# A change to a kernel

A Trainium2 kernel in Tile for eight cores. Each change is traced through the code before it is run; then its result is given, and at the end why.

## The inputs

From the reference program:

~~~python
D_MODEL = 1024
BATCH = 1
SEQ = 256
DEPTH = 1
CHUNK = 64
HEAD_DIM = 64
FOX_HEADS = 8
HGRN_HEADS = 8
FOX_WIDTH = FOX_HEADS * HEAD_DIM
HGRN_WIDTH = HGRN_HEADS * HEAD_DIM
N_BRANCHES = 2
Q_BLOCK = 128
N_EXPERTS = 16
N_GROUPS = 4
EXPERTS_PER_GROUP = N_EXPERTS // N_GROUPS
TOP_K = 2
D_EXPERT = D_MODEL
MOE_BLOCK = 512
LN_EPS = 1e-5
RMS_EPS = 1e-6
MASK_VALUE = -1e30
ALPHA = (2 * DEPTH) ** 0.25
BETA = (8 * DEPTH) ** -0.25
IN_SIZES = (FOX_WIDTH, FOX_WIDTH, FOX_WIDTH, FOX_HEADS, HGRN_WIDTH, HGRN_WIDTH, HGRN_WIDTH, HGRN_WIDTH, N_BRANCHES * D_MODEL)
N_IN = sum(IN_SIZES)
VALUE_SLOTS = (2, 6)
FOX_F_SLOT = 3
kernel_name = 'hybrid_fox_hgrn2_grouped_moe_deepnorm'
_drawn_inputs = setup_float32
def setup_float32(seed: int = 0) -> dict:
    key = jax.random.key(0)
    ks = jax.random.split(key, 24)
    nrm = jax.random.normal
    f32 = jnp.float32
    col_scale = jnp.concatenate([jnp.full((s,), BETA if i in VALUE_SLOTS else 1.0, f32) for i, s in enumerate(IN_SIZES)])
    fox_f_off = sum(IN_SIZES[:FOX_F_SLOT])
    b_in = 0.02 * nrm(ks[4], (DEPTH, N_IN), f32)
    b_in = b_in.at[:, fox_f_off:fox_f_off + FOX_HEADS].add(jnp.linspace(1.0, 4.0, FOX_HEADS))
    return {
        'x': nrm(ks[0], (BATCH, SEQ, D_MODEL), f32),
        'ln_in_g': 1.0 + 0.02 * nrm(ks[1], (D_MODEL,), f32),
        'ln_in_b': 0.02 * nrm(ks[2], (D_MODEL,), f32),
        'w_in': nrm(ks[3], (DEPTH, D_MODEL, N_IN), f32) * D_MODEL ** -0.5 * col_scale,
        'b_in': b_in,
        'w_fox_branch': nrm(ks[5], (DEPTH, FOX_WIDTH, D_MODEL), f32) * FOX_WIDTH ** -0.5 * BETA,
        'hgrn_lb_logits': 0.1 * nrm(ks[6], (DEPTH, HGRN_WIDTH), f32),
        'hgrn_norm_g': 1.0 + 0.02 * nrm(ks[7], (DEPTH, HGRN_WIDTH), f32),
        'w_hgrn_branch': nrm(ks[8], (DEPTH, HGRN_WIDTH, D_MODEL), f32) * HGRN_WIDTH ** -0.5 * BETA,
        'w_mix_out': nrm(ks[9], (DEPTH, D_MODEL, D_MODEL), f32) * D_MODEL ** -0.5 * BETA,
        'b_mix_out': 0.02 * nrm(ks[10], (DEPTH, D_MODEL), f32),
        'ln1_g': 1.0 + 0.02 * nrm(ks[11], (DEPTH, D_MODEL), f32),
        'ln1_b': 0.02 * nrm(ks[12], (DEPTH, D_MODEL), f32),
        'router_w': nrm(ks[13], (D_MODEL, N_EXPERTS), f32) * D_MODEL ** -0.5,
        'router_b': 0.01 * nrm(ks[14], (N_EXPERTS,), f32),
        'expert_w1': nrm(ks[15], (DEPTH, N_EXPERTS, D_MODEL, D_EXPERT), f32) * D_MODEL ** -0.5,
        'expert_w3': nrm(ks[16], (DEPTH, N_EXPERTS, D_MODEL, D_EXPERT), f32) * D_MODEL ** -0.5 * BETA,
        'expert_w2': nrm(ks[17], (DEPTH, N_EXPERTS, D_EXPERT, D_MODEL), f32) * D_EXPERT ** -0.5 * BETA,
        'ln2_g': 1.0 + 0.02 * nrm(ks[18], (DEPTH, D_MODEL), f32),
        'ln2_b': 0.02 * nrm(ks[19], (DEPTH, D_MODEL), f32),
    }
def setup_float32(seed=0):
    import zlib
    import numpy as np
    out = dict(_drawn_inputs(seed))
    spreads = {}
    factors = {'hgrn_norm_g': 22.971,
     'ln2_g': 24.3,
     'ln2_b': 23.848,
     'b_mix_out': 2.724,
     'router_b': 2.692}
    for name, (base, spread) in spreads.items():
        noise = np.random.default_rng([zlib.crc32(name.encode()), seed]).standard_normal(out[name].shape)
        drawn = base * np.exp(spread * noise) if base else spread * noise
        out[name] = __import__('jax').numpy.asarray(drawn.astype(out[name].dtype))
    for name, factor in factors.items():
        out[name] = (out[name] * factor).astype(out[name].dtype)
    return out
def setup_inputs():
    return {k: jnp.asarray(v).astype(jnp.bfloat16) for k, v in setup_float32(0).items()}
~~~

## The kernel

This version passes the check below. Parts that the changes do not touch are left out, as marked.

~~~python
import ml_dtypes
import numpy as np
import concourse.bass as bass
from concourse import mybir
F32 = mybir.dt.float32
BF = mybir.dt.bfloat16
AF = mybir.ActivationFunctionType
OP = mybir.AluOpType
AX = mybir.AxisListType
GROUPS = [list(range(8))]
ALPHA = 2.0 ** 0.25
LN_EPS = 1e-5
RMS_EPS = 1e-6
CAP = 56
SL = 64
KORD = (0, 5, 1, 6, 2, 7, 3, 4)
WARM = 31
G1, G2, G3, G4 = 13, 19, 25, 26
PIECES = ((0, 512), (512, 768), (768, 1024))
ET = mybir.EngineType
LNEXP = "natural_log_exp_and_others"
ALL8 = ("core_a", "core_b", "hbm")
def input_shard_spec():
    return {
        "w_fox_branch": (None, None, ALL8),
        "w_hgrn_branch": (None, None, ALL8),
        "hgrn_norm_g": (None, ALL8),
        "w_mix_out": (None, ALL8, None),
        "expert_w1": (None, ALL8, None, None),
        "expert_w3": (None, ALL8, None, None),
        "expert_w2": (None, ALL8, None, None),
    }
def _consts():
# ... lines 34 to 46 left out
    C = np.concatenate([np.asarray(a, dtype=np.float64) for _, a in parts], 1).astype(np.uint8)
    off, o = {}, 0
    for k in ("U", "L4", "L5", "L6", "M70", "L0", "L1", "L2", "L3", "SU", "B64", "Q4", "SEL", "LM"):
        off[k] = o
        o += 64 if k == "SEL" else 448 if k == "LM" else 128
    off["end"] = o
    own = np.zeros((8, 128, 2, 32))
# ... lines 54 to 59 left out
def kernel(tc, ins, outs):
    nc = tc.nc
    out = outs[0]
    PS = bass.MemoryType.PSUM
# ... lines 64 to 66 left out
    NC = off["end"]
    V, S, T, G = nc.vector, nc.scalar, nc.tensor, nc.gpsimd
    with (
        tc.tile_pool(name="sb", bufs=1) as sb,
        tc.tile_pool(name="ps", bufs=8, space=PS) as psp,
        tc.manual_schedule(engines={ET.PE, ET.Activation, ET.DVE, ET.SP}),
    ):
        def bank(name, dt=F32):
            return psp.tile([128, 512 if dt == F32 else 1024], dt, name=name, tag="b")
        S.preload_act_table_set(LNEXP)
        x = ins["x"]
        xs = sb.tile([128, 2, 1024], BF, name="xs", tag="s_xs")
        nc.sync.dma_start(out=xs[:, 0, :], in_=x[0, 0:128, :])
        nc.scalar.dma_start(out=xs[:, 1, :], in_=x[0, 128:256, :])
        ident = sb.tile([128, 128], BF, name="ident")
        iod = sb.tile([128, 128], F32, name="iod")
        G.iota(iod[:], [[1, 128]], base=0, channel_multiplier=-1, allow_small_or_imprecise_dtypes=True)
        G.tensor_scalar(ident[:], iod[:], 0.0, None, OP.is_equal)
        lnrow = sb.tile([16, 128], BF, name="lnrow")
        G.dma_start(out=lnrow[0:8, :], in_=ins["ln_in_g"].rearrange("(a b) -> a b", b=128))
# ... lines 87 to 90 left out
        W = sb.tile([128, 8, 706], BF, name="W")
        bro = sb.tile([1, 706], BF, name="bro")
# ... lines 93 to 95 left out
        SEGS = ((2056, 2, 512, 64, 194), (1024, 1, 0, 64, 128), (1544, 2, 1536, 64, 322), (0, 2, 512, 64, 0), (3592, 2, 1024, 128, 450))
        wff = sb.tile([128, 8], BF, name="wff")
        wffa = sb.tile([128, 8, 8], BF, name="wffa")
        def wload(base, nseg, step, n, dst):
            wv = w_in[0].rearrange("(k p) n -> p k n", p=128)
            for s in range(nseg):
                nc.sync.dma_start(
                    out=W[:, :, dst + s * n : dst + (s + 1) * n],
                    in_=wv[:, :, bass.ds(spid * n + (base + s * step), n)],
                )
        def bload(base, nseg, step, n, dst):
            src = b_in[:, bass.ds(gpid * n + base, (nseg - 1) * step + n)]
            if nseg > 1:
                src = bass.AP(src.tensor, src.offset, [src.ap[0], [step, nseg], [1, n]])
                G.dma_start(out=bro[:, dst : dst + nseg * n].rearrange("p (s n) -> p s n", s=nseg), in_=src)
            else:
                G.dma_start(out=bro[:, dst : dst + n], in_=src)
        for i_, a in enumerate(SEGS[:4]):
# ... lines 114 to 121 left out
        ngrow = sb.tile([1, 64], BF, name="ngrow")
        G.dma_start(out=ngrow[:], in_=ins["hgrn_norm_g"][:, :])
        vrow = sb.tile([4, 7, 256], BF, name="vrow")
        VN = ("ln_in_g", "ln_in_b", "b_mix_out", "ln1_g", "ln1_b", "ln2_g", "ln2_b")
        for i_, n in enumerate(VN):
            v = ins[n]
            v = (v if len(v.shape) == 1 else v[0]).rearrange("(q c) -> q c", q=4)
            G.dma_start(out=vrow[:, i_, :], in_=v)
        cst8 = sb.tile([128, Cn.shape[1]], mybir.dt.uint8, name="cst8")
        nc.sync.dma_start(out=cst8[:], in_=c_dram[:, :])
        cst = sb.tile([128, NC], BF, name="cst")
        wload(*SEGS[4])
        own = sb.tile([128, 64], BF, name="own")
        nc.sync.dma_start(out=own[:], in_=o_dram[bass.ds(spid, 1), :, :].rearrange("o p f -> (o p) f"))
        WB = sb.tile([128, 8, 128], BF, name="WB")
        nc.sync.dma_start(out=WB[0:64], in_=ins["w_fox_branch"][0].rearrange("(c r) n -> c r n", r=8))
        nc.sync.dma_start(out=WB[64:128], in_=ins["w_hgrn_branch"][0].rearrange("(c r) n -> c r n", r=8))
        WM = sb.tile([128, 1024], BF, name="WM")
        nc.sync.dma_start(out=WM[:], in_=ins["w_mix_out"][0])
        RW = sb.tile([128, 4, 32], BF, name="RW")
        nc.sync.dma_start(out=RW[:], in_=ins["router_w"].rearrange("(q p j) e -> p q (j e)", q=4, j=2))
        rbrow = sb.tile([1, 16], BF, name="rbrow")
        nc.sync.dma_start(out=rbrow[:], in_=ins["router_b"].rearrange("(o e) -> o e", o=1))
        EW = {}
        chunks = []
        for nm in ("expert_w1", "expert_w3", "expert_w2"):
            EW[nm] = sb.tile([128, 2, 8, 1024], BF, name=nm)
        def wchunk(nm, e, k0, k1, c0, c1):
            src = ins[nm][0, e].rearrange("(k p) n -> p k n", p=128)
            ch = nc.sync.dma_start(out=EW[nm][:, e, k0:k1, c0:c1], in_=src[:, k0:k1, c0:c1])
            chunks.append(ch)
        plan = []
        for nm, e in (("expert_w1", 0), ("expert_w3", 0), ("expert_w1", 1), ("expert_w3", 1)):
            for k in range(8):
                plan.append((nm, e, k, k + 1, 0, 1024))
        for (c0, c1), ks in zip(PIECES, (((0, 4), (4, 8)), ((0, 8),), ((0, 4), (4, 6), (6, 7), (7, 8)))):
            for k, kn in ks:
                for e in range(2):
                    plan.append(("expert_w2", e, k, kn, c0, c1))
        def load_chunks(upto, *insts):
            first = len(chunks)
            for a in plan[first:upto]:
                wchunk(*a)
            for inst in insts if upto > first else ():
                tc.add_manual_dep(chunks[first].ins, inst.ins.name, mybir.DependencyInfo(mybir.DependencyClass.Sync, mybir.DependencyReason.DATA), reason="pace")
        load_chunks(G1)
        def cc(name, n=128):
            return cst[:, off[name] : off[name] + n]
        ones = sb.tile([128, 128], BF, name="ones")
        V.memset(ones[:], 1.0)
        negi = sb.tile([128, 128], BF, name="negi")
        G.tensor_scalar(negi[:], ident[:], -1e30, None, OP.mult)
        identf = sb.tile([128, 128], F32, name="identf")
        S.activation(out=identf[:], in_=ident[:], func=AF.Copy)
        a_hi = float(np.float32(ml_dtypes.bfloat16(ALPHA)))
        idal = sb.tile([128, 2, 128], BF, name="idal")
        S.activation(out=idal[:, 0, :], in_=ident[:], func=AF.Copy, scale=a_hi)
        S.activation(out=idal[:, 1, :], in_=ident[:], func=AF.Copy, scale=ALPHA - a_hi)
        eps_ln = sb.tile([128, 1], F32, name="eps_ln")
        V.memset(eps_ln[:], LN_EPS)
        eps_rms = sb.tile([128, 1], F32, name="eps_rms")
        V.memset(eps_rms[:], RMS_EPS)
        zero256 = sb.tile([128, 256], BF, name="zero256")
        V.memset(zero256[:], 0.0)
        one_c = sb.tile([128, 1], F32, name="one_c")
        V.memset(one_c[:], 1.0)
        ones256 = sb.tile([1, 256], BF, name="ones256")
        V.memset(ones256[:], 1.0)
        ones_f = sb.tile([1, 128], F32, name="ones_f")
        V.memset(ones_f[:], 1.0)
        eps_row = sb.tile([1, 2], F32, name="eps_row")
        V.memset(eps_row[:, 0:1], 0.0)
        V.memset(eps_row[:, 1:2], LN_EPS)
        code = cst8[:, off8["V"] : off8["V"] + 128]
        def level_half(j, h):
            m = 64 >> j
            return [ap.rearrange("p (n two m) -> p n two m", two=2, m=m)[:, :, h, :] for ap in (cc(f"L{j}"), code)]
# ... lines 199 to 207 left out
        tokc = sb.tile([128, 128], F32, name="tokc")
        iot = sb.tile([128, 128], F32, name="iot")
        G.iota(iot[:], [[1, 128]], base=256, channel_multiplier=0, allow_small_or_imprecise_dtypes=True)
        iom = sb.tile([128, SL], F32, name="iom")
        G.memset(iom[:, CAP:SL], -1.0)
        G.tensor_copy(iom[:, 0:CAP], iot[:, 0:CAP])
        def warm(n, wide=0):
            wp = bank("wp")
            for _ in range(wide):
                T.matmul(wp[:, 0:512].rearrange("p (a b) -> p a b", a=4), ones[:], ones[:].unsqueeze(1).broadcast_to([128, 4, 128]), start=True, stop=True)
            for _ in range(n - 4 * wide):
                T.matmul(wp[:, 0:128], ones[:], ones[:], start=True, stop=True)
        vpid = nc.vector.partition_id()
        lnp = bank("lnp", BF)
        lngb = sb.tile([128, 16], F32, name="lngb")
        xh = sb.tile([128, 2, 1024], BF, name="xh")
        warm(52, 6)
        T.transpose(lnp[:, 0:16], lnrow[:], ident[0:16, 0:16])
        ptk = [(bank(f"pt{kg}", BF), kg, n) for kg, n in ((0, 4), (4, 1), (5, 3))]
        pt = [b_[:, 256 * j : 256 * j + 256] for b_, _, n in ptk for j in range(n)]
        st = [sb.tile([128, 2, 6], F32, name=f"st{t}") for t in range(2)]
        mv = [sb.tile([128, 2], F32, name=f"mv{t}") for t in range(2)]
        rs = [sb.tile([128, 1], F32, name=f"rs{t}") for t in range(2)]
        def bn(t, j):
            V.bn_stats(out=st[t][:, j, :], in_=xs[:, t, 512 * j : 512 * j + 512])
        def rstd(t):
            V.bn_aggr(out=mv[t][:], in_=st[t][:].rearrange("p a b -> p (a b)"))
            S.activation(out=rs[t][:], in_=mv[t][:, 1:2], func=AF.Ln, bias=eps_ln[:], scale=1.0)
            S.activation(out=rs[t][:], in_=rs[t][:], func=AF.Exp, scale=-0.5)
        def normed(t):
            V.tensor_scalar(xh[:, t, :], xs[:, t, :], mv[t][:, 0:1], rs[t][:, 0:1], OP.subtract, OP.mult)
            for kk in range(8):
                T.transpose(pt[kk][:, 128 * t : 128 * t + 128], xh[:, t, 128 * kk : 128 * kk + 128], ident[:, 0:128])
            warm(8)
        bn(0, 0)
# ... lines 243 to 251 left out
        xT = sb.tile([128, 8, 256], BF, name="xT")
        for kk in KORD:
            src = pt[kk]
            if kk < 5:
                V.tensor_scalar(xT[:, kk, :], src, lngb[:, kk : kk + 1], lngb[:, 8 + kk : 9 + kk], OP.mult, OP.add)
            else:
                S.activation(out=xT[:, kk, :], in_=src, func=AF.Identity, bias=lngb[:, 8 + kk : 9 + kk], scale=lngb[:, kk : kk + 1])
        for j in (0, 1, 2, 3, 4, 5, 6):
# ... lines 260 to 269 left out
        DCOL = ((194, 256), (322, 192), (386, 384))
        def dmajor(qi, ks):
            c0, b0 = DCOL[qi]
            for k in ks:
                for h in range(2):
                    o = dm[qi][64 * h : 64 * h + 64, 0:128]
                    if k < 8:
                        T.matmul(o, W[:, k, c0 : c0 + 64], xT[:, k, 128 * h : 128 * h + 128], start=(k == KORD[0]), stop=False)
                    else:
                        T.matmul(o, bro[:, b0 : b0 + 64], ones[0:1, :], start=False, stop=True)
        for ks in (KORD[:4], KORD[4:]):
            for k in ks:
                for t in range(2):
                    T.matmul(tv[:, t, :], xT[:, k, 128 * t : 128 * t + 128], W[:, k, 128:322], start=(k == 0 and t == 0), stop=False)
            if 0 in ks:
                dmajor(0, ks)
        for t in range(2):
            T.matmul(tv[:, t, 0:64], ones[0:1, :], bro[:, 128:192], start=False, stop=False)
            T.matmul(tv[:, t, 64:66], ones[0:1, :], bro[:, 448:450], start=False, stop=False)
            T.matmul(tv[:, t, 66:194], ones[0:1, :], bro[:, 256:384], start=False, stop=(t == 1))
        dmajor(0, KORD[4:] + (8,))
        dmajor(1, KORD + (8,))
        qkp = bank("qkp")
        for k in range(8):
            T.matmul(qkp[:, 0:256], W[:, k, 0:128], xT[:, k, :], start=(k == 0), stop=False)
        T.matmul(qkp[:, 0:256], bro[:, 0:128], ones256[:], start=False, stop=True)
        za = sb.tile([128, 2, 66], F32, name="za")
        zr = sb.tile([128, 2, 66], F32, name="zr")
        sph = sb.tile([128, 2, 66], BF, name="sph")
        spl = sb.tile([128, 2, 66], BF, name="spl")
        xc = sb.tile([128, 3, 128], F32, name="xc")
        sg = sb.tile([128, 3, 128], F32, name="sg")
        kq = sb.tile([128, 3, 128], BF, name="kq")
        sgx = sb.tile([128, 2, 128], F32, name="sgx")
        vF = sb.tile([128, 2, 64], BF, name="vF")
        vH = sb.tile([128, 2, 64], BF, name="vH")
        S.activation(out=za[:], in_=tv[:, :, 64:130], func=AF.Abs)
        S.activation(out=za[:], in_=za[:], func=AF.Exp, scale=-1.0)
        S.activation(out=za[:], in_=za[:], func=AF.Ln, bias=one_c[:])
# ... lines 309 to 314 left out
        S.activation(out=sg[:, 0:2, :], in_=xc[:, 0:2, :], func=AF.Exp, scale=-1.0)
        S.activation(out=sg[:, 0:2, :], in_=sg[:, 0:2, :], func=AF.Ln, bias=one_c[:])
        S.activation(out=kq[:, 0, :], in_=sg[:, 0, :], func=AF.Exp, scale=-1.0)
        S.activation(out=sgx[:, 0, :], in_=sg[:, 1, :], func=AF.Exp, scale=-1.0)
        V.tensor_copy(vH[:], tv[:, :, 130:194])
        V.tensor_copy(vF[:], tv[:, :, 0:64])
        hgn = sb.tile([128, 128], F32, name="hgn")
        EA, EB = bank("EA"), bank("EB")
        for dst, cos in ((EA, (off["L0"], off["L0"])), (EB, (off["L4"], off["U"]))):
            for hl, sp_ in enumerate((sph, spl)):
                for h in range(2):
                    T.matmul(dst[64 * h : 64 * h + 64, :], sp_[:, h, 2:66], cst[:, cos[h] : cos[h] + 512], start=(hl == 0), stop=(hl == 1))
        ngp = bank("ngp")
        dm[2] = bank("dm2")
        spb = sb.tile([128, 4, 128], BF, name="spb")
        G.tensor_copy(spb[:, 0:2, :], sph[:, :, 0:1].broadcast_to([128, 2, 128]))
        G.tensor_copy(spb[:, 2:4, :], spl[:, :, 0:1].broadcast_to([128, 2, 128]))
        D = sb.tile([128, 8, 128], BF, name="D", tag="s_D")
        KD = sb.tile([128, 8, 128], BF, name="KD", tag="s_KD")
        QD = sb.tile([128, 8, 128], BF, name="QD", tag="s_QD")
        kx = sb.tile([128, 128], BF, name="kx")
        qT = sb.tile([64, 256], BF, name="qT")
        kT = sb.tile([64, 256], BF, name="kT")
        gg = sb.tile([128, 128], F32, name="gg")
        V.tensor_tensor(kq[:, 1, :], sgx[:, 0, :], dm[1][:, 0:128], OP.mult)
        S.activation(out=qT[:], in_=qkp[0:64, 0:256], func=AF.Copy, scale=0.125)
        for a, E_ in enumerate((EA, EB)):
            sl = slice(4 * a, 4 * a + 4)
            S.activation(out=D[:, sl, :], in_=E_[:].rearrange("p (a b) -> p a b", a=4), func=AF.Exp, scale=-1.0)
            if a:
                S.activation(out=kT[:], in_=qkp[64:128, 0:256], func=AF.Copy)
            V.tensor_tensor(KD[:, sl, :], D[:, sl, :], kq[:, 0:1, :].broadcast_to([128, 4, 128]), OP.mult)
            V.tensor_tensor(QD[:, sl, :], D[:, sl, :], kq[:, 1:2, :].broadcast_to([128, 4, 128]), OP.mult)
        V.tensor_copy(kx[64:128, :], KD[0:64, 7, :])
        def slot(h, j):
            return j if j < 4 else (j if h == 0 else j + 1)
        def right(ap, m):
            return ap.rearrange("p (n two m) -> p n two m", two=2, m=m)[:, :, 1, :]
        PT = [bank(f"PT{h}") for h in range(2)]
# ... lines 354 to 356 left out
        def gla_scores(j):
            m = 64 >> j
            for h in range(2):
                sl = slot(h, j)
                hp = slice(64 * h, 64 * h + 64)
                T.matmul(
                    PT[h][:, 64 * j : 64 * j + 64].rearrange("p (n m) -> p n m", m=m),
                    KD[hp, sl, :], right(QD[hp, sl, :], m), start=True, stop=True,
                )
        for qb in (1, 0):
            sc, n = scs[qb], 128 * (qb + 1)
            for t in range(qb + 1):
                for hl in range(2):
                    T.matmul(sc[:, 128 * t : 128 * t + 128], spb[:, 2 * hl + t, :], cc("U"), start=(qb == 1 and t == 0 and hl == 0), stop=False)
                    if t == 0 and qb == 1:
                        T.matmul(sc[:, 128:256], spb[:, 2 * hl + t, :], ones[:], start=False, stop=False)
            T.matmul(sc[:, n - 128 : n], negi[:], cc("SU"), start=False, stop=False)
        for qb in (1, 0):
            sc, n = scs[qb], 128 * (qb + 1)
            T.matmul(sc[:, 0:n], qT[:, 128 * qb : 128 * qb + 128], kT[:, 0:n], start=False, stop=(qb == 0))
        for h in range(2):
            hp = slice(64 * h, 64 * h + 64)
            T.matmul(PDs[h], kq[hp, 0, :], kq[hp, 1, :], start=True, stop=True)
        for j in range(4):
            gla_scores(j)
        for h in range(2):
            T.matmul(ngp[64 * h : 64 * h + 64, 0:1], ngrow[:, :], ones[0:1, 0:1], start=True, stop=True)
        dmajor(2, KORD + (8,))
        for j in range(4, 7):
            gla_scores(j)
        T.matmul(PD[:, 128:256], kx[64:128, :], QD[64:128, 4, :], start=True, stop=True)
        gp = bank("gp")
        def gates(gi, k0, k1):
            o = gp[:, 256 * gi : 256 * gi + 256]
            for k in range(k0, k1):
                if k < 8:
                    T.matmul(o, W[:, k, 450 + 128 * gi : 578 + 128 * gi], xT[:, k, :], start=(k == 0), stop=False)
                else:
                    T.matmul(o, bro[:, 450 + 128 * gi : 578 + 128 * gi], ones256[:], start=False, stop=True)
        AT = sb.tile([128, 2, 448], BF, name="AT")
        AD = sb.tile([128, 3, 128], BF, name="AD")
# ... lines 398 to 401 left out
        nm = [sb.tile([128, 1], F32, name=f"nm{qb}") for qb in range(2)]
        sm = [sb.tile([128, 1], F32, name=f"sm{qb}") for qb in range(2)]
        pe = [sb.tile([128, 128 * (qb + 1)], F32, name=f"pe{qb}") for qb in range(2)]
        pb = [sb.tile([128, 128 * (qb + 1)], BF, name=f"pb{qb}") for qb in range(2)]
        pT = [sb.tile([128, 128 * (qb + 1)], BF, name=f"pT{qb}") for qb in range(2)]
        def gla_out(h):
            o = oTp[64 * h : 64 * h + 64, 0:128]
            T.matmul(o, vH[:, h, :], AD[:, h, :], start=True, stop=False)
            if h == 1:
                T.matmul(o, vH[:, 0, :], AD[:, 2, :], start=False, stop=False)
            for j in range(7):
                m = 64 >> j
                T.matmul(
                    right(o, m), vH[:, h, :], AT[:, h, 64 * j : 64 * j + 64].rearrange("p (n m) -> p n m", m=m),
                    start=False, stop=(j == 6),
                )
        def fox_max(qb):
            V.tensor_reduce(nm[qb][:], scs[qb], AX.X, OP.max, negate=True)
            S.activation(out=pe[qb][:], in_=scs[qb], func=AF.Exp, bias=nm[qb][:], scale=1.0, accum_out=sm[qb][:])
        def fox_norm(qb):
            V.reciprocal(sm[qb][:], sm[qb][:])
            (V, G)[qb].tensor_scalar(pb[qb][:], pe[qb][:], sm[qb][:, 0:1], None, OP.mult)
        def fox_trans(qb):
            for kb in range(qb + 1):
                T.transpose(ptps[qb][:, 128 * kb : 128 * kb + 128], pb[qb][:, 128 * kb : 128 * kb + 128], ident[:, 0:128])
            S.activation(out=pT[qb][:], in_=ptps[qb], func=AF.Copy)
        sq = sb.tile([128, 128], BF, name="sq")
        og = sb.tile([128, 128], F32, name="og")
        rr = sb.tile([128, 128], F32, name="rr")
        oF = bank("oF")[0:64, 0:256]
        fox_max(1)
        ng = sb.tile([128, 1], F32, name="ng")
        V.tensor_copy(ng[:], ngp[:, 0:1])
        V.tensor_scalar(xc[:, 2, :], dm[2][:, 0:128], -40.0, None, OP.max)
        S.activation(out=sg[:, 2, :], in_=xc[:, 2, :], func=AF.Exp, scale=-1.0)
        S.activation(out=sg[:, 2, :], in_=sg[:, 2, :], func=AF.Ln, bias=one_c[:])
        S.activation(out=sgx[:, 1, :], in_=sg[:, 2, :], func=AF.Exp, scale=-1.0)
        S.activation(out=AD[:, 2, :], in_=PD[:, 128:256], func=AF.Copy)
        V.tensor_tensor(AT[:, 0, :], PT[0][:, 0:448], cst[:, off["LM"] : off["LM"] + 448], OP.mult)
        V.tensor_tensor(AD[:, 0, :], PDs[0], ident[:, 0:128], OP.mult)
        fox_norm(1)
        V.tensor_tensor(AD[:, 1, :], PDs[1], ident[:, 0:128], OP.mult)
        V.tensor_tensor(AT[:, 1, :], PT[1][:, 0:448], cst[:, off["LM"] : off["LM"] + 448], OP.mult)
        fox_max(0)
# ... lines 446 to 455 left out
        S.activation(out=sq[:], in_=oTp[:, 0:128], func=AF.Square, scale=0.125)
        V.tensor_tensor(og[:], oTp[:, 0:128], gg[:], OP.mult)
        fox_trans(0)
        T.matmul(msp, cc("B64"), sq[:], start=True, stop=True)
        S.activation(out=rr[:], in_=msp, func=AF.Ln, bias=eps_rms[:])
        S.activation(out=rr[:], in_=rr[:], func=AF.Exp, scale=-0.5)
# ... lines 462 to 465 left out
        snd = sb.tile([128, 256], BF, name="snd")
        for h in range(2):
            hp = slice(64 * h, 64 * h + 64)
            snd_i = V.tensor_tensor(snd[64:128, 128 * h : 128 * h + 128], og[hp, :], rr[hp, :], OP.mult)
        snd_j = S.activation(out=snd[0:64, :], in_=oF, func=AF.Copy)
        load_chunks(G2, snd_i, snd_j)
        tok_i = G.tensor_scalar(tokc[:].rearrange("p (q t) -> p q t", q=4), cst8[:, off8["TOK"] : off8["TOK"] + 32].unsqueeze(1).broadcast_to([128, 4, 32]), 1.0 / 1024.0, None, OP.mult)
        pace = mybir.DependencyInfo(mybir.DependencyClass.Sync, mybir.DependencyReason.DATA)
        tc.add_manual_dep(tok_i.ins, snd_j.ins.name, pace, reason="pace")
        oall = sb.tile([128, 8, 256], BF, name="oall")
        def allgather(dst, src, pat, sizes=None):
            with tc.collective(replica_groups=GROUPS, shared_outs=[d for d in dst], sems=1) as c:
                (r,) = c.sems
                tot = 0
                for d, s_ in zip(dst, src):
                    tot += c.remote_dma_broadcast_einops(d, s_, remote_sem=r, repeat=pat, sizes=sizes)
                c.wait_inc(r, tot, acquire=[d for d in dst])
        def alltoall(dst, src, pat):
            with tc.collective(replica_groups=GROUPS, shared_outs=[dst], sems=1) as c:
                (r,) = c.sems
                tot = c.remote_dma_broadcast_einops(dst, src, remote_sem=r, rearrange=pat)
                c.wait_inc(r, tot, acquire=[dst])
        allgather([oall[0:64, :, :], oall[64:128, :, :]], [snd[0:64, :], snd[64:128, :]], "R (p r) f -> S (R p) r f", sizes={"r": 8})
        gt = sb.tile([128, 512], F32, name="gt", tag="s_gt")
        V.tensor_scalar(gt[:], gp[:], -40.0, None, OP.max)
        S.activation(out=gt[:], in_=gt[:], func=AF.Exp, scale=-1.0)
        S.activation(out=gt[:], in_=gt[:], func=AF.Ln, bias=one_c[:])
        S.activation(out=gt[:], in_=gt[:], func=AF.Exp, scale=-1.0)
        vecs = {}
        for i_ in range(0, 7, 2):
            n = min(2, 7 - i_)
            vp = bank(f"vp{i_}")
            T.matmul(vp[:, 0 : 256 * n], cst[0:4, off["Q4"] : off["Q4"] + 128], vrow[:, i_ : i_ + n, :], start=True, stop=True)
            vt = sb.tile([128, n, 256], BF, name=f"vt{i_}")
            if i_ < 4:
                V.tensor_copy(vt[:], vp[:, 0 : 256 * n].rearrange("p (a b) -> p a b", a=n))
            else:
                S.activation(out=vt[:], in_=vp[:, 0 : 256 * n].rearrange("p (a b) -> p a b", a=n), func=AF.Copy)
            for a in range(n):
                vecs[VN[i_ + a]] = vt[:, a, :]
# ... lines 506 to 509 left out
        res = sb.tile([128, 256], F32, name="res")
# ... lines 511 to 517 left out
        m1 = sb.tile([128, 8, 16], F32, name="m1", tag="s_m1")
        m2 = sb.tile([128, 8, 16], F32, name="m2", tag="s_m2")
        mx = sb.tile([128, 256], BF, name="mx")
        zs = sb.tile([128, 2, 1024], BF, name="zs")
        zr1 = sb.tile([128, 2, 1024], BF, name="zr1")
        zs_is = []
        def evac(dst, src, i):
            if i % 2 == 0:
                return V.tensor_copy(dst, src)
            return S.activation(out=dst, in_=src, func=AF.Copy)
        def half(ap, t):
            return ap.rearrange("f (s t p) -> f s t p", t=2, p=16)[:, :, t, :]
        for t in range(2):
# ... lines 531 to 535 left out
            for n in range(2):
                zp = bank(f"zp{t}{n}")
                T.matmul(zp[:], mx[:, 128 * t : 128 * t + 128], WM[:, 512 * n : 512 * n + 512], start=True, stop=True)
                if t == 0 or n == 1:
                    zs_is.append(S.activation(out=zs[:, t, 512 * n : 512 * n + 512], in_=zp[:], func=AF.Copy))
                else:
                    zs_is.append(V.tensor_copy(zs[:, t, 512 * n : 512 * n + 512], zp[:]))
        z1p = [bank(f"z1p{i}") for i in range(2)]
        for p in z1p:
            T.matmul(p[:, 0:256], identf[:], res[:], start=True, stop=False)
        load_chunks(G3, *zs_is[2:])
        with tc.collective(replica_groups=GROUPS, shared_outs=[zr1[:, 0, :], zr1[:, 1, :]], sems=1) as c:
# ... lines 548 to 551 left out
        def reduce_quarter(p, src, q, to):
            for t in range(2):
                T.matmul(p[32 * to : 32 * to + 32, 0:256], cst[:, off["SEL"] + 32 * t : off["SEL"] + 32 * t + 32], src[:, t, 256 * q : 256 * q + 256], start=False, stop=(t == 1))
        def row_sums(zp, z, sums, hp, hp2, name):
            junk = sb.tile([128, 256], BF, name=name + "_j", tag="ln_j")
            S.activation(out=junk[hp2, :], in_=zp[0][hp2, 0:256], func=AF.Square, accum_out=sums[hp2, 1:2])
            V.scalar_tensor_tensor(z[hp, :], zp[1][hp, 0:256], 1.0, zero256[hp, :], OP.mult, OP.add, accum_out=sums[hp, 0:1])
        def layer_norm_rows(z, sums, g, b, name):
            sp = bank(name + "_sp")
            T.matmul(sp[:, 0:2], ones_f[:], eps_row[:], start=True, stop=False)
            T.matmul(sp[:, 0:2], tokc[:], sums[:], start=False, stop=True)
            rv = sb.tile([128, 1], F32, name=name + "_rv")
            V.tensor_scalar(rv[:], sp[:, 0:1], sp[:, 0:1], -1.0, OP.mult, OP.mult)
            mt = sb.tile([128, 1], F32, name=name + "_mt")
            V.tensor_copy(mt[:], sp[:, 0:1])
            S.activation(out=rv[:], in_=sp[:, 1:2], func=AF.Ln, bias=rv[:], scale=1.0)
            u = sb.tile([128, 256], F32, name=name + "_u", tag="ln_u")
            V.scalar_tensor_tensor(u[:], z[:], mt[:, 0:1], g, OP.subtract, OP.mult)
            S.activation(out=rv[:], in_=rv[:], func=AF.Exp, scale=-0.5)
            o = sb.tile([128, 256], BF, name=name + "_o")
            V.scalar_tensor_tensor(o[:], u[:], rv[:, 0:1], b, OP.mult, OP.add)
            return o
        z1 = sb.tile([128, 256], F32, name="z1")
        s1 = sb.tile([128, 2], F32, name="s1")
# ... lines 576 to 580 left out
        XW = 1024
        X = sb.tile([32, XW], BF, name="X")
        xis = []
        for q in range(4):
            src, dst = x1[32 * q : 32 * q + 32, :], X[:, 256 * q : 256 * q + 256]
            if q % 2 == 0:
                xi = G.tensor_copy(dst, src)
            else:
                xi = S.activation(out=dst, in_=src, func=AF.Copy)
            if q >= 2:
                xis.append(xi)
        xtp = bank("xtp", BF)
        for j in range(2):
            T.transpose(xtp[:, 128 * j : 128 * j + 128], x1[:, j:256:2], ident[:, 0:128])
        x1T = sb.tile([128, 2, 128], BF, name="x1T")
        V.tensor_copy(x1T[:], xtp[:, 0:256].rearrange("p (j t) -> p j t", j=2))
        lgp = bank("lgp")
        for q in range(4):
            for j in range(2):
                T.matmul(lgp[0:32, 0:16], x1T[:, j, 32 * q : 32 * q + 32], RW[:, q, 16 * j : 16 * j + 16], start=(q == 0 and j == 0), stop=False)
        T.matmul(lgp[0:32, 0:16], ones[0:1, 0:32], rbrow[:], start=False, stop=True)
        lg16 = lgp[0:32, 0:16]
        lg44 = lg16.rearrange("p (g e) -> p g e", g=4)
        nm1 = sb.tile([32, 1], F32, name="nm1")
        lg_i = V.tensor_reduce(nm1[:], lg16, AX.X, OP.max, negate=True)
        load_chunks(G4, lg_i)
        gm = sb.tile([32, 4], F32, name="gm")
        V.tensor_reduce(gm[:], lg44, AX.X, OP.max)
        lgm = sb.tile([32, 16], F32, name="lgm")
        V.tensor_scalar(gm[:], gm[:], nm1[:, 0:1], 0.0, OP.add, OP.is_lt)
        V.scalar_tensor_tensor(lgm[:].rearrange("p (g e) -> p g e", g=4), gm[:].unsqueeze(2).broadcast_to([32, 4, 4]), -1e30, lg44, OP.mult, OP.add)
        ew = sb.tile([32, 16], F32, name="ew")
        S.activation(out=ew[:], in_=lgm[:], func=AF.Exp, bias=nm1[:], scale=1.0)
        S.preload_act_table_set("silu_and_others")
        t8 = sb.tile([32, 8], F32, name="t8")
        V.max(t8[:], lgm[:])
        den = sb.tile([32, 1], F32, name="den")
        ew_i = V.scalar_tensor_tensor(ew[:], lgm[:], t8[:, 1:2], ew[:], OP.is_ge, OP.mult, accum_out=den[:])
        V.reciprocal(den[:], den[:])
        gw = sb.tile([32, 16], BF, name="gw")
# ... lines 621 to 623 left out
        XA = sb.tile([128, 2, XW], BF, name="XA")
        GA = sb.tile([128, 2, 16], BF, name="GA")
# ... lines 626 to 629 left out
                nx += c.remote_dma_broadcast_einops(XA[:, t, :], X[16 * t : 16 * t + 16, :], remote_sem=rx, repeat="R p f -> S (R p) f")
            for t in range(2):
                ng_ += c.remote_dma_broadcast_einops(GA[:, t, :], gw[16 * t : 16 * t + 16, :], remote_sem=rg, repeat="R p f -> S (R p) f")
            c.wait_inc(rg, ng_, acquire=[GA[:, 0, :], GA[:, 1, :]])
            c.wait_inc(rx, nx, acquire=[XA[:, 0, :], XA[:, 1, :]])
        own_g = GA[:, :, bass.ds(vpid * 2, 2)]
        mk = sb.tile([128, 2, 2], BF, name="mk")
        V.tensor_scalar(mk[:], own_g, 0.0, None, OP.is_gt)
        go = sb.tile([128, 2, 2], F32, name="go")
        V.tensor_copy(go[:], own_g)
        rkp = bank("rkp")
        T.matmul(rkp[:, 0:4], cc("SU"), mk[:].rearrange("p t e -> p (t e)"), start=True, stop=False)
        T.matmul(rkp[:, 2:4], ones[:], mk[:, 0, :], start=False, stop=True)
        cnp = bank("cnp")
        for t in range(2):
            T.matmul(cnp[0:1, 0:2], ones[:, 0:1], mk[:, t, :], start=(t == 0), stop=(t == 1))
        warm(6)
        rk = sb.tile([128, 4], F32, name="rk")
        V.scalar_tensor_tensor(rk[:], mk[:].rearrange("p t e -> p (t e)"), 256.0, rkp[:, 0:4], OP.mult, OP.add)
        cnt = sb.tile([1, 1], mybir.dt.int32, name="cnt")
        V.tensor_reduce(cnt[:], cnp[0:1, 0:2], AX.X, OP.max)
        P = sb.tile([128, 4, SL], BF, name="P")
        V.tensor_tensor(P[:], iom[:].unsqueeze(1).broadcast_to([128, 4, SL]), rk[:].unsqueeze(2).broadcast_to([128, 4, SL]), OP.is_equal)
        yov = sb.tile([128, 2, 1024], BF, name="yov", tag="s_xs")
        yov_i = G.memset(yov[:], 0.0)
        tc.add_manual_dep(yov_i.ins, snd_j.ins.name, mybir.DependencyInfo(mybir.DependencyClass.Sync, mybir.DependencyReason.DATA), reason="pace")
        hTt = [sb.tile([128, 8, SL], BF, name=f"hT{e}") for e in range(2)]
        for e in range(2):
            G.memset(hTt[e][:, :, CAP:SL], 0.0)
        def further_tokens():
            rkt = sb.tile([128, 2, 2, 2], F32, name="rkt")
            for r in range(2):
                V.tensor_scalar(rkt[:, :, r, :], rk[:].rearrange("p (t e) -> p e t", t=2), float(-CAP - 128 * r), None, OP.add)
            got = sb.tile([128, 2, 2], F32, name="got")
            V.tensor_copy(got[:], go[:].rearrange("p t e -> p e t"))
            bk = [bank(f"more{i}") for i in range(4)]
            bkt = bank("moret", BF)
            with tc.For_i(0, 2) as e:
                with tc.For_i(0, 2) as r:
                    Pi = sb.tile([128, 2, 128], BF, name="Pi")
                    rki = rkt[:, bass.ds(e, 1), bass.ds(r, 1), :].rearrange("p a b t -> p (a b t)")
                    V.tensor_tensor(Pi[:], iot[:].unsqueeze(1).broadcast_to([128, 2, 128]), rki.unsqueeze(2).broadcast_to([128, 2, 128]), OP.is_equal)
                    PGi = sb.tile([128, 2, 128], BF, name="PGi")
                    goi = got[:, bass.ds(e, 1), :].rearrange("p a t -> p (a t)")
                    V.tensor_tensor(PGi[:], Pi[:], goi.unsqueeze(2).broadcast_to([128, 2, 128]), OP.mult)
                    xgi = sb.tile([128, 8, 128], BF, name="xgi")
                    for kg in range(2):
                        xpi = bk[kg]
                        for k in range(4):
                            kk = 4 * kg + k
                            for t in range(2):
                                T.matmul(xpi[:, 128 * k : 128 * k + 128], XA[:, t, 128 * kk : 128 * kk + 128], Pi[:, t, :], start=(t == 0), stop=(t == 1))
                        V.tensor_copy(xgi[:, 4 * kg : 4 * kg + 4, :], xpi[:].rearrange("p (k s) -> p k s", k=4))
                    pgi = bkt
                    for t in range(2):
                        T.transpose(pgi[:, 128 * t : 128 * t + 128], PGi[:, t, :], ident[:])
                    PGTi = sb.tile([128, 256], BF, name="PGTi")
                    V.tensor_copy(PGTi[:], pgi[:, 0:256])
                    hi = sb.tile([128, 1024], BF, name="hi", tag="s_QD")
                    for n in range(2):
                        cols = slice(512 * n, 512 * n + 512)
                        hb = bk[2 * n : 2 * n + 2]
                        for i, w in enumerate(("expert_w1", "expert_w3")):
                            for k in range(8):
                                T.matmul(hb[i][:], xgi[:, k, :], EW[w][:, bass.ds(e, 1), k, cols].rearrange("p a n -> p (a n)"), start=(k == 0), stop=(k == 7))
                        hsi = sb.tile([128, 512], F32, name="hsi", tag="s_gt")
                        S.activation(out=hsi[:], in_=hb[0][:], func=AF.Silu)
                        V.tensor_tensor(hi[:, cols], hsi[:], hb[1][:], OP.mult)
                    htp = bkt
                    for m in range(8):
                        T.transpose(htp[:, 128 * m : 128 * m + 128], hi[:, 128 * m : 128 * m + 128], ident[:])
                    hTi = sb.tile([128, 8, 128], BF, name="hTi", tag="s_KD")
                    V.tensor_copy(hTi[:].rearrange("p m s -> p (m s)"), htp[:])
                    ybi = sb.tile([128, 1024], BF, name="ybi", tag="hs1")
                    for n in range(2):
                        cols = slice(512 * n, 512 * n + 512)
                        ypi = bk[n]
                        for m in range(8):
                            T.matmul(ypi[:], hTi[:, m, :], EW["expert_w2"][:, bass.ds(e, 1), m, cols].rearrange("p a n -> p (a n)"), start=(m == 0), stop=(m == 7))
                        V.tensor_copy(ybi[:, cols], ypi[:])
                        for t in range(2):
                            spi = bk[2 + t]
                            T.matmul(spi[:], PGTi[:, 128 * t : 128 * t + 128], ybi[:, cols], start=True, stop=True)
                            V.tensor_tensor(yov[:, t, cols], yov[:, t, cols], spi[:], OP.add)
        xps = [bank(f"xp{kg}") for kg in range(2)]
        for kk in range(8):
            for t in range(2):
                T.matmul(xps[kk // 4][:, 128 * (kk % 4) : 128 * (kk % 4) + 128], XA[:, t, 128 * kk : 128 * kk + 128], P[:, 2 * t : 2 * t + 2, :].rearrange("p e s -> p (e s)"), start=(t == 0), stop=(t == 1))
        xg = sb.tile([128, 8, 128], BF, name="xg", tag="s_D")
        for kg in range(2):
            evac(xg[:, 4 * kg : 4 * kg + 4, :], xps[kg][:].rearrange("p (k s) -> p k s", k=4), kg)
        cval = nc.values_load(cnt[0:1, 0:1], min_val=0, max_val=256)
        with tc.If(cval > CAP, preferred_fallthrough_block=False):
            further_tokens()
        hTs = []
        for e in range(2):
            hp_ = {}
            for nm in ("expert_w1", "expert_w3"):
                hb = [bank(f"h_{nm}_{e}")]
                hb.append(hb[0] if nm == "expert_w1" else bank(f"h2_{nm}_{e}"))
                hp_[nm] = hb
                for m in range(8):
                    for k in range(8):
                        T.matmul(hb[m // 4][:, CAP * m : CAP * m + CAP], EW[nm][:, e, k, 128 * m : 128 * m + 128], xg[:, k, SL * e : SL * e + CAP], start=(k == 0), stop=(k == 7))
                if e == 0 and nm == "expert_w1":
                    PG = sb.tile([128, 4, SL], BF, name="PG")
                    V.tensor_tensor(PG[:], P[:], go[:].rearrange("p t e -> p (t e)").unsqueeze(2).broadcast_to([128, 4, SL]), OP.mult)
                    pgp = bank("pgp", BF)
                    for t in range(2):
                        T.transpose(pgp[:, 128 * t : 128 * t + 128], PG[:, 2 * t : 2 * t + 2, :].rearrange("p e s -> p (e s)"), ident[:, 0:128])
                    PGT = sb.tile([128, 256], BF, name="PGT")
                    V.tensor_copy(PGT[:], pgp[:, 0:256])
            hs = sb.tile([128, 512], F32, name=f"hs{e}", tag="s_gt" if e == 0 else "hs1")
            S.activation(out=hs[:, 0 : 8 * CAP], in_=hp_["expert_w1"][0][:, 0 : 8 * CAP], func=AF.Silu)
            hT = hTt[e]
            for a in range(2):
                sl = slice(4 * CAP * a, 4 * CAP * a + 4 * CAP)
                V.tensor_tensor(hT[:, 4 * a : 4 * a + 4, 0:CAP], hs[:, sl].rearrange("p (m s) -> p m s", s=CAP), hp_["expert_w3"][a][:, sl].rearrange("p (m s) -> p m s", s=CAP), OP.mult)
            hTs.append(hT)
        S.preload_act_table_set(LNEXP)
        yp = [[bank(f"yp{n}{a}") for a in range(2)] for n in range(3)]
        yb = sb.tile([128, 1024], BF, name="yb", tag="s_KD")
        ys, yr = zs, zr1
        sp_ = []
        def scatter(n):
            c0, c1 = PIECES[n]
            w = (c1 - c0) // 2
            sps = sp_[n]
            for a in range(2):
                evac(yb[:, c0 + w * a : c0 + w * a + w], yp[n][a][:, 0:w], a)
            T.matmul(sps[0], PGT[:, 0:128], yb[:, c0:c1], start=True, stop=True)
            V.tensor_tensor(ys[:, 0, c0:c1], sps[0], yov[:, 0, c0:c1], OP.add)
            T.matmul(sps[1], PGT[:, 128:256], yb[:, c0:c1], start=(n == 1), stop=True)
            if n == 1:
                V.tensor_tensor(ys[:, 1, c0:c1], sps[1], yov[:, 1, c0:c1], OP.add)
            else:
                S.activation(out=ys[:, 1, c0:c1], in_=sps[1], func=AF.Copy)
        bk = [[bank(f"sp{t}{i}") for t in range(2)] for i in range(2)]
        def more(n):
            c0, c1 = PIECES[n]
            sp_.append([b_[:, 0 : c1 - c0] for b_ in bk[n % 2]])
            if n != 1:
                T.matmul(sp_[n][1], ident[:], yov[:, 1, c0:c1], start=True, stop=False)
        def w2(n, *runs):
            c0, c1 = PIECES[n]
            w = (c1 - c0) // 2
            for i in range(max(r[2] - r[1] for r in runs)):
                for a in range(2):
                    for e, m0, m1 in runs:
                        m = m0 + i
                        if m < m1:
                            T.matmul(yp[n][a][SL * e : SL * e + SL, 0:w], hTs[e][:, m, :], EW["expert_w2"][:, e, m, c0 + w * a : c0 + w * a + w], start=(m == 0), stop=(m == 7))
        more(0)
        w2(0, (0, 0, 8), (1, 0, 8))
        w2(1, (0, 0, 4))
        scatter(0)
        w2(1, (0, 4, 8), (1, 0, 4))
        w2(1, (1, 4, 8))
        more(1)
        w2(2, (0, 0, 4))
        more(2)
        scatter(1)
        w2(2, (0, 4, 6), (1, 0, 4))
        w2(2, (0, 6, 8), (1, 4, 6))
        w2(2, (1, 6, 8))
        scatter(2)
        z2p = [bank(f"z2p{i}") for i in range(2)]
        for p, sh in zip(z2p, (64, 0)):
            for h in range(2):
                for i in range(2):
                    o = (64 * h + sh) % 128
                    T.matmul(p[o : o + 64, 0:256], idal[:, i, 64 * h : 64 * h + 64], x1[:], start=(i == 0), stop=False)
        z2 = sb.tile([128, 256], F32, name="z2")
        s2 = sb.tile([128, 2], F32, name="s2")
        with tc.collective(replica_groups=GROUPS, shared_outs=[yr[:, :, c0:c1] for c0, c1 in PIECES], sems=3) as c:
            for n, (c0, c1) in enumerate(PIECES):
                inc = c.remote_dma_broadcast_einops(yr[:, :, c0:c1], ys[:, :, c0:c1], remote_sem=c.sems[n], rearrange="R (S p) t f -> S (R p) t f")
                c.wait_inc(c.sems[n], inc, acquire=[yr[:, :, c0:c1]])
                q0, q1 = c0 // 256, c1 // 256
                for q in range(q0, q1):
                    reduce_quarter(z2p[0], yr, q, (q + 2) % 4)
                    reduce_quarter(z2p[1], yr, q, q)
                o = 32 * ((q0 + 2) % 4)
                row_sums(z2p, z2, s2, slice(32 * q0, 32 * q1), slice(o, o + 32 * (q1 - q0)), f"z2{n}")
        o2 = layer_norm_rows(z2, s2, vecs["ln2_g"], vecs["ln2_b"], "l2")
        ov = out[0].rearrange("(r i) f -> i r f", r=8)
        parts = [slice(32 * q, 32 * q + 32) for q in range(4)]
        with tc.collective(replica_groups=GROUPS, shared_outs=[oall[p_, :, :] for p_ in parts], sems=4) as c:
            incs = [c.remote_dma_broadcast_einops(oall[p_, :, :], o2[p_, :], remote_sem=c.sems[n], repeat="R p f -> S p R f") for n, p_ in enumerate(parts)]
            for n, p_ in enumerate(parts):
                c.wait_inc(c.sems[n], incs[n], acquire=[oall[p_, :, :]])
        for q in range(4):
            (nc.sync if q % 2 == 0 else nc.scalar).dma_start(out=ov[:, :, 256 * q : 256 * q + 256], in_=oall[32 * q : 32 * q + 32, :, :])
~~~

## The check

Each version is built for the chip and then run in the instruction-level simulator with its race detector on. The run must end, and the outputs must be finite and agree with the reference within bounds. A version can fail by a data race, a semaphore race, a deadlock, NaN or inf, wrong values, a read of memory that it has not written, or a refusal by the build. The simulator fills memory that was never written with NaN and refuses most reads of bytes that still belong to an earlier tile. Tile gives a tile its slot at its first write; tiles of one tag take their slots in the order in which the code first writes them, while other ready work may be reordered; a deadlock over slots is found when the kernel is built.

## Change 1, to the kernel above

~~~diff
--- before.py
+++ after.py
@@ -747,6 +747,13 @@
                 V.tensor_tensor(hT[:, 4 * a : 4 * a + 4, 0:CAP], hs[:, sl].rearrange("p (m s) -> p m s", s=CAP), hp_["expert_w3"][a][:, sl].rearrange("p (m s) -> p m s", s=CAP), OP.mult)
             hTs.append(hT)
         S.preload_act_table_set(LNEXP)
+        hsp = bank("hsp", BF)
+        for e in range(2):
+            T.transpose(hsp[SL * e : SL * e + SL, 0:128], hTs[e][:, 7, :], ident[:, 0:128])
+        hS = sb.tile([128, 128], BF, name="hS")
+        S.activation(out=hS[:], in_=hsp[:, 0:128], func=AF.Copy)
+        Hp = bank("Hp")
+        Ht = sb.tile([128, 2, 256], BF, name="Ht")
         yp = [[bank(f"yp{n}{a}") for a in range(2)] for n in range(3)]
         yb = sb.tile([128, 1024], BF, name="yb", tag="s_KD")
         ys, yr = zs, zr1
@@ -757,10 +764,10 @@
             sps = sp_[n]
             for a in range(2):
                 evac(yb[:, c0 + w * a : c0 + w * a + w], yp[n][a][:, 0:w], a)
-            T.matmul(sps[0], PGT[:, 0:128], yb[:, c0:c1], start=True, stop=True)
+            T.matmul(sps[0], PGT[:, 0:128], yb[:, c0:c1], start=(n < 2), stop=True)
             V.tensor_tensor(ys[:, 0, c0:c1], sps[0], yov[:, 0, c0:c1], OP.add)
-            T.matmul(sps[1], PGT[:, 128:256], yb[:, c0:c1], start=(n == 1), stop=True)
-            if n == 1:
+            T.matmul(sps[1], PGT[:, 128:256], yb[:, c0:c1], start=(n < 2), stop=True)
+            if n < 2:
                 V.tensor_tensor(ys[:, 1, c0:c1], sps[1], yov[:, 1, c0:c1], OP.add)
             else:
                 S.activation(out=ys[:, 1, c0:c1], in_=sps[1], func=AF.Copy)
@@ -768,7 +775,7 @@
         def more(n):
             c0, c1 = PIECES[n]
             sp_.append([b_[:, 0 : c1 - c0] for b_ in bk[n % 2]])
-            if n != 1:
+            if n == 2:
                 T.matmul(sp_[n][1], ident[:], yov[:, 1, c0:c1], start=True, stop=False)
         def w2(n, *runs):
             c0, c1 = PIECES[n]
@@ -778,9 +785,13 @@
                     for e, m0, m1 in runs:
                         m = m0 + i
                         if m < m1:
-                            T.matmul(yp[n][a][SL * e : SL * e + SL, 0:w], hTs[e][:, m, :], EW["expert_w2"][:, e, m, c0 + w * a : c0 + w * a + w], start=(m == 0), stop=(m == 7))
+                            T.matmul(yp[n][a][SL * e : SL * e + SL, 0:w], hTs[e][:, m, :], EW["expert_w2"][:, e, m, c0 + w * a : c0 + w * a + w], start=(m == 0), stop=(m == (6 if n == 2 else 7)))
         more(0)
-        w2(0, (0, 0, 8), (1, 0, 8))
+        w2(0, (0, 0, 4), (1, 0, 4))
+        for e in range(2):
+            T.matmul(Hp[:, 256 * e : 256 * e + 256], hS[SL * e : SL * e + SL, :], PGT[SL * e : SL * e + SL, :], start=True, stop=True)
+        S.activation(out=Ht[:].rearrange("p e t -> p (e t)"), in_=Hp[:], func=AF.Copy)
+        w2(0, (0, 4, 8), (1, 4, 8))
         w2(1, (0, 0, 4))
         scatter(0)
         w2(1, (0, 4, 8), (1, 0, 4))
@@ -790,8 +801,11 @@
         more(2)
         scatter(1)
         w2(2, (0, 4, 6), (1, 0, 4))
-        w2(2, (0, 6, 8), (1, 4, 6))
-        w2(2, (1, 6, 8))
+        w2(2, (0, 6, 7), (1, 4, 6))
+        w2(2, (1, 6, 7))
+        for e in range(2):
+            for t in range(2):
+                T.matmul(sp_[2][t], Ht[:, e, 128 * t : 128 * t + 128], EW["expert_w2"][:, e, 7, PIECES[2][0] : PIECES[2][1]], start=(e == 0 and t == 0), stop=False)
         scatter(2)
         z2p = [bank(f"z2p{i}") for i in range(2)]
         for p, sh in zip(z2p, (64, 0)):
~~~

### Trace

1. The hunks in order, without judgement.
 - Hunk 1: new bank `hsp` (BF), two transposes of `hTs[e][:, 7, :]`, SBUF `hS` [128,128] BF, bank `Hp` (F32), SBUF `Ht` [128,2,256] BF.
 - Hunk 2: `scatter`: start flags become `n < 2` for both halves, and the VectorE add of `yov` for t=1 applies to n=0 and n=1.
 - Hunk 3: `more(n)` seeds only for n=2.
 - Hunk 4: `w2` stop at m=6 for n=2.
 - Hunk 5: `w2(0, ...)` is split at m=4. Between the halves come two matmuls into `Hp` and one copy to `Ht`.
 - Hunk 6: n=2 runs m=0..6 only. Four matmuls `Ht` × row block 7 of `expert_w2` go into `sp_[2][t]` before `scatter(2)`.

2. Transposes. The input is [128, 64] and the identity [128, 128], so the output is [64, 128], matching `hsp[SL * e : SL * e + SL, 0:128]` at partitions 0 and 64. Both dtypes are BF. There are 128 elements from column 0, so every pair fills an aligned word. The contraction covers 128 rows in both, and the outputs are different column tiles, quadrants 0-1 and 2-3. The Trainium skill's "PSUM — Partial Sum Buffer" allows disjoint partition sets of one bank for column tiles. Are columns 56..63 of `hTs[e]` written? `G.memset(hTt[e][:, :, CAP:SL], 0.0)` writes them for both e, and the VectorE product writes 0..55. `hS` reads all 128 rows of `hsp`, both halves written. This place holds.

3. Algebra of the moved block. `hS[64e+s, p]` is hidden unit 7·128+p of slot s. `PGT[64e+s, 128t+tok]` is the gated placement. `Hp[p, 256e + tok]` is their sum over s. `Ht[:, e, 128t:128t+128]` (K=128, M=128) against `EW["expert_w2"][:, e, 7, 768:1024]` (N=256) gives the m=7 share of the final rows. The other share goes through `yp[2]` with m=0..6. The runs are e=0: 0-3, 4-5, 6; e=1: 0-3, 4-5, 6. Each m occurs once, and the stop at m=6 fits. For n=0, the calls are m=0..3 for both e, then 4..7 for both e: complete. n=1 is unchanged. Values agree apart from rounding.

4. Accumulation bits in `sp_[2]`. Both are the first 256 columns of `bk[0][t]`. For t=1, `more(2)` issues `ident` × `yov` with start. `Ht` for e=0 and e=1 then adds without start, and `scatter(2)` adds with `start=(n < 2)` false. For t=0, the e=0 matmul starts, e=1 adds, and the scatter matmul adds. `yov` for t=0 is added by `V.tensor_tensor(ys[:, 0, c0:c1], ...)`. For n=0, both halves start, and both get `yov` on VectorE, once each. No term is doubled or lost. The reuse of `bk[0]` after `scatter(0)` needs VectorE's reads finished. Those are cross-engine accesses of one tile, which Tile orders.

5. PSUM slots, 8 of tag "b". First-write order from the change on, up to z2p: `hsp`, yp00, yp01, `Hp`, yp10, yp11, bk00, bk01, yp20, yp21, bk10, bk11, z2p×2. `hsp` ends at the copy to `hS`, before any `Hp` matmul. At `Hp`: yp0 ×2 and `Hp`. At bk01: yp0 ×2, `Hp`, yp1 ×2, bk0 ×2 = 7 at most. At yp21: yp1 ×2, bk0 ×2, yp2 ×2 = 6, since `scatter(0)` evacuated yp0. At bk11: 8, counting yp1, already evacuated by then. z2p takes freed banks. No wait depends on a later instruction, so no cycle is found.

6. SBUF grows by 256 + 1024 bytes per partition. `EW` is 98,304 bytes and `W` 11,296. The other large tiles are 2 to 4 KiB each, so growth is small. The new copies read PSUM and write SBUF on ScalarE with Copy, a filler function in every table set.

7. The two matmuls into `Hp`: `T.matmul(Hp[:, 256 * e : 256 * e + 256], hS[SL * e : SL * e + SL, :], PGT[SL * e : SL * e + SL, :], start=True, stop=True)`.
 - e=0: K=64 at partitions 0-63, row tile 0, M=128, N=256, output columns 0..255, 1024 bytes.
 - e=1: K=64 at partitions 64-127, row tile 64, columns 256..511, the other half of the same 2 KiB bank, on all four quadrants.
 - The second start clears the first's bits, not its data. Nothing is added later, so the values would survive that.
 - Is anything ordering the two writes in time? They are adjacent on TensorE with no instruction between them. Their operands are both ready, and they use disjoint row groups. "TensorE: Matmul & The Clock Gate" states that such tiles run together, starts about 4 ns apart, so at N=256 the output streams overlap for almost their whole length. Completion in program order is not exclusion.
 - The PSUM page states that different row tiles may not access one bank at the same time, and that two such writes from one tiling mode into one bank × quadrant raise the collision error from 4 fp32 columns up. Here there are 256.
 - Does Tile add a wait? Between two TensorE instructions it gives queue order only, and row tiles sharing a bank are its named exception. No semaphore results.

8. Comparison with the printed score code. `gla_scores` has the same row split, `KD[hp, ...]` for h=0,1, but writes `PT[h]`, one bank per row tile. `PDs[h]` is defined in a left-out line, so its banks are not known. No printed line puts adjacent row tiles 0 and 64 in one bank. `z2p`, `reduce_quarter` and `w2` contract over 128 rows and share banks only across column tiles. The `Hp` pair is therefore a new kind of access here.

9. The four `Ht` matmuls: K=128, full array, banks bk00 and bk01. Nothing overlaps by row tile. `Ht` is written by ScalarE from `Hp` long before. The `Hp` read waits for both writers, but that does not separate the writers from each other.

10. Weighing. The arithmetic, flags, slots and space hold. The one fault is the pair into `Hp`: row tiles 0 and 64 in one bank at once, ordered by nothing, on every schedule because the two are adjacent. What remains open is whether the simulator's detector models row tiles. If it does not, the values come out right and the version passes. The forecast is a PSUM bank conflict at `Hp`.

Verdict before the run: it fails with a data race (chance of passing: 40 in 100).

### Result

The version failed with a data race.

~~~text
concourse.bass_interp.WorkerRaceCondition: Worker process crashed during simulation: 1 (exit code 1), 2 (exit code 1), 3 (exit code 1), 4 (exit code 1), 5 (exit code 1), 6 (exit code 1), 7 (exit code 1), 8 (exit code 1)
Worker 1 raised bass_rust.PsumBankConflict: PSUM bank conflict (core 0): PE WRITE(Hp_1355) and the earlier PE WRITE(Hp_1355) both use PSUM bank 0, partitions 0-31, and nothing orders them: the earlier instruction is PE instruction #1272 and engine PE is only synchronized with PE instructions through #1238. PSUM collision: two Tensor Engine matmuls from different row tiles (stationary operands at SBUF partitions 0 and 64, tiling mode 64x128) write the same PSUM bank quadrant (partitions 0-127 and 0-127) without ordering. The PE array runs different row tiles of one tiling mode concurrently; on  [cut]
Prior Instruction I-1384 :  PE Matmult out=[dt.float32@Hp_1355_set:[[512, 128], [1, 256]]] in=[dt.bfloat16@PGT_1142_set:[[256, 64], [1, 256]], dt.bfloat16@hS_1353_set:[[128, 64], [1, 128]]] start_tensor_calc=True stop_tensor_calc=True tile_size=(64, 128) tile_position=(0, 0) ldweights=False  layer=timed_kernel
Current Instruction I-1385 :  PE Matmult out=[dt.float32@Hp_1355_set+256:[[512, 128], [1, 256]]] in=[dt.bfloat16@PGT_1142_set+16384:[[256, 64], [1, 256]], dt.bfloat16@hS_1353_set+8192:[[128, 64], [1, 128]]] start_tensor_calc=True stop_tensor_calc=True tile_size=(64, 128) tile_position=(64, 0) ldweights=False  update:S[PE_88]+=18 layer=timed_kernel
Prior Instruction Traceback:
File "kernel.py", line 792, in kernel
T.matmul(Hp[:, 256 * e : 256 * e + 256], hS[SL * e : SL * e + SL, :], PGT[SL * e : SL * e + SL, :], start=True, stop=True)
~~~

## Trying a fix

Step 7 found this fault: the earlier I-1384 (`tile_position=(0, 0)`, PE #1272) and the current I-1385 (`tile_position=(64, 0)`) are its `Hp` pair for e=0 and e=1, unordered in bank 0. Each row tile needs its own bank, as `gla_scores` gives `PT[h]`.

~~~diff
--- before.py
+++ after.py
@@ -753,5 +753,5 @@
         hS = sb.tile([128, 128], BF, name="hS")
         S.activation(out=hS[:], in_=hsp[:, 0:128], func=AF.Copy)
-        Hp = bank("Hp")
+        Hp = [bank(f"Hp{e}") for e in range(2)]
         Ht = sb.tile([128, 2, 256], BF, name="Ht")
         yp = [[bank(f"yp{n}{a}") for a in range(2)] for n in range(3)]
@@ -790,6 +790,7 @@
         w2(0, (0, 0, 4), (1, 0, 4))
         for e in range(2):
-            T.matmul(Hp[:, 256 * e : 256 * e + 256], hS[SL * e : SL * e + SL, :], PGT[SL * e : SL * e + SL, :], start=True, stop=True)
-        S.activation(out=Ht[:].rearrange("p e t -> p (e t)"), in_=Hp[:], func=AF.Copy)
+            T.matmul(Hp[e][:, 0:256], hS[SL * e : SL * e + SL, :], PGT[SL * e : SL * e + SL, :], start=True, stop=True)
+        for e in range(2):
+            S.activation(out=Ht[:, e, :], in_=Hp[e][:, 0:256], func=AF.Copy)
         w2(0, (0, 4, 8), (1, 4, 8))
         w2(1, (0, 0, 4))
~~~

Two live tiles never share a bank, so the row tiles at 0 and 64 write apart. The new risk is the eighth slot: at `bk01` the two `yp0`, two `Hp`, two `yp1` and two `bk0` tiles make eight, and both `Hp` tiles end at copies that depend on nothing later. At `bk11` the count stays eight. SBUF does not grow. A later fault in the four `Ht` matmuls may have been hidden, but their flags and sums hold. Chance of passing: 88 in 100.

The patched version passed the check.

The pass confirms that separate tiles `Hp0` and `Hp1` end the conflict and that eight slots suffice; the patched version was not run on a chip. The patch cures the fault and adds no wait between the row tiles. It gives up one more PSUM slot and turns one ScalarE copy into two. Keeping both row tiles in one bank would instead need a wait that lets the e=1 matmul start only once the e=0 matmul has completed.

## Why change 1 failed

The rule that decides is in the Trainium skill's "PSUM — Partial Sum Buffer": different row tiles may not write one bank × quadrant at the same time, and disjoint columns do not help. Tile adds nothing beyond queue order between two adjacent TensorE writes of one tile. Before the change no such pair existed at these lines. A chip would be harmed too, by the rule that step 7 cites; this kernel was not run on one.

The trace in hindsight. Step 7 decided it, and the message confirms its row tiles, the shared bank and the missing order. Step 9 also holds: the read waits for both writers, which does not separate them.

Step 1 counts six hunks, but the diff has five: its hunks 4 and 5 are one. Nothing turns on this. Step 10's open doubt is settled: the detector does model row tiles. Step 8 rightly left the banks of `PDs[h]` open, as their definition is left out. The failing run did not test the values and bits of steps 3 and 4. The patched version keeps that arithmetic and those flags and passes, so in the simulator they hold.

With two `Hp` banks the bound at bk01 rises from 7 to 8, which the build accepts. It is an upper bound, since `scatter(0)` has written its copies of yp0 before the first write there.

To carry over. When a change adds matmuls of different row tiles, such as partitions 0-63 and 64-127, with no wait between them for the earlier one's completion, check that they do not write the same PSUM bank and quadrant. A separate PSUM tile for each row tile is the simple way under Tile. Disjoint columns and TensorE queue order do not separate them.
